# A change to a kernel

A Trainium2 kernel in Tile for eight cores. Each change is traced through the code before it is run; then its result is given, and at the end why.

## The inputs

From the reference program:

~~~python
D_MODEL = 2048
BATCH = 1
SEQ = 512
DEPTH = 1
CHUNK = 64
Q_BLOCK = 128
HEAD_DIM = 128
N_HEADS_DIFF = D_MODEL // 256
DIFF_QK_DIM = HEAD_DIM // 2
N_HEADS_FOX = D_MODEL // 256
WIDTH_DIFF = N_HEADS_DIFF * HEAD_DIM
WIDTH_FOX = N_HEADS_FOX * HEAD_DIM
D_IN_PROJ = 3 * WIDTH_DIFF + 3 * WIDTH_FOX + N_HEADS_FOX
D_FF = 4 * D_MODEL
EPS = 1e-6
OFF_QA = WIDTH_DIFF
OFF_KA = 2 * WIDTH_DIFF
OFF_VA = 3 * WIDTH_DIFF
OFF_QB = 3 * WIDTH_DIFF + WIDTH_FOX
OFF_KB = 3 * WIDTH_DIFF + 2 * WIDTH_FOX
OFF_VB = 3 * WIDTH_DIFF + 3 * WIDTH_FOX
kernel_name = "hybrid_diff_fox_gated_block"
_drawn_inputs = setup_float32
def setup_float32(seed: int = 0) -> dict:
    key = jax.random.key(0)
    ks = jax.random.split(key, 24)
    f32 = jnp.float32
    def dense(k, fan_in, fan_out):
        return jax.random.normal(k, (DEPTH, fan_in, fan_out), f32) * fan_in ** -0.5
    def gain(k, n):
        return 1.0 + 0.05 * jax.random.normal(k, (DEPTH, n), f32)
    def small(k, n, scale=0.01):
        return scale * jax.random.normal(k, (DEPTH, n), f32)
    return {
        "x": jax.random.normal(ks[0], (BATCH, SEQ, D_MODEL), f32),
        "norm_mix": gain(ks[1], D_MODEL),
        "w_in": dense(ks[2], D_MODEL, D_IN_PROJ),
        "b_forget": 2.0 + 0.5 * jax.random.normal(ks[3], (DEPTH, N_HEADS_FOX), f32),
        "qnorm_diff": gain(ks[4], DIFF_QK_DIM),
        "knorm_diff": gain(ks[5], DIFF_QK_DIM),
        "lambda_q1": small(ks[6], DIFF_QK_DIM, 0.1),
        "lambda_k1": small(ks[7], DIFF_QK_DIM, 0.1),
        "lambda_q2": small(ks[8], DIFF_QK_DIM, 0.1),
        "lambda_k2": small(ks[9], DIFF_QK_DIM, 0.1),
        "subln_diff": gain(ks[10], HEAD_DIM),
        "qnorm_fox": gain(ks[11], HEAD_DIM),
        "knorm_fox": gain(ks[12], HEAD_DIM),
        "w_branch_diff": dense(ks[13], WIDTH_DIFF, D_MODEL),
        "w_branch_fox": dense(ks[14], WIDTH_FOX, D_MODEL),
        "w_gate": dense(ks[15], D_MODEL, 2 * D_MODEL),
        "b_gate": small(ks[16], 2 * D_MODEL),
        "w_out": dense(ks[17], D_MODEL, D_MODEL),
        "norm_mlp": gain(ks[18], D_MODEL),
        "w_mlp_up": dense(ks[19], D_MODEL, D_FF),
        "w_mlp_down": dense(ks[20], D_FF, D_MODEL),
    }
def setup_float32(seed=0):
    import zlib
    import numpy as np
    out = dict(_drawn_inputs(seed))
    spreads = {}
    factors = {'qnorm_diff': 3.07,
     'lambda_q1': 132.872,
     'lambda_k2': 166.166,
     'qnorm_fox': 6.37,
     'knorm_fox': 7.322,
     'b_gate': 24.169,
     'lambda_k1': 4.879}
    for name, (base, spread) in spreads.items():
        noise = np.random.default_rng([zlib.crc32(name.encode()), seed]).standard_normal(out[name].shape)
        drawn = base * np.exp(spread * noise) if base else spread * noise
        out[name] = __import__('jax').numpy.asarray(drawn.astype(out[name].dtype))
    for name, factor in factors.items():
        out[name] = (out[name] * factor).astype(out[name].dtype)
    return out
def setup_inputs():
    return {k: jnp.asarray(v).astype(jnp.bfloat16) for k, v in setup_float32(0).items()}
~~~

## The kernel

This version passes the check below.

~~~python
import heapq
from concourse import mybir
import concourse.bass as bass
from concourse.masks import make_identity
ALL = [list(range(8))]
BF = mybir.dt.bfloat16
F32 = mybir.dt.float32
ALU = mybir.AluOpType
AF = mybir.ActivationFunctionType
AX = mybir.AxisListType
EPS = 1e-6
NEG = -1.0e30
SYNC = mybir.DependencyInfo(mybir.DependencyClass.Sync, mybir.DependencyReason.DATA)
def input_shard_spec():
    c = ("core_a", "core_b", "hbm")
    return {
        "x": (None, None, c),
        "norm_mix": (None, c),
        "norm_mlp": (None, c),
        "w_branch_diff": (None, None, c),
        "w_branch_fox": (None, None, c),
        "w_out": (None, None, c),
        "w_mlp_up": (None, None, c),
        "w_mlp_down": (None, c, None),
    }
class Pipe:
    def __init__(self):
        self.now = 0.0
        self.heap = []
        self.n = 0
        self.free = {"A": 0.0, "D": 0.0, "P": 0.0}
    def op(self, e, cost, t):
        self.free[e] = max(self.free[e], t) + cost
        return self.free[e] + 130
    def add(self, gen, ready=None):
        heapq.heappush(self.heap, (self.now if ready is None else ready, self.n, gen))
        self.n += 1
    def step(self, until=None):
        while self.heap and (until is None or self.heap[0][0] <= until):
            ready, _, gen = heapq.heappop(self.heap)
            self.now = max(self.now, ready)
            r = next(gen, None)
            if r is not None:
                self.now += r[0]
                self.add(gen, r[1])
    def mm(self, cost, fn):
        self.step(self.now)
        fn()
        self.now += cost
def kernel(tc, ins, outs):
    nc = tc.nc
    ET = mybir.EngineType
    with (
        tc.manual_schedule(engines={ET.PE, ET.DVE, ET.Activation, ET.Pool, ET.SP}),
        tc.sbuf_pool(name="big", bufs=1) as big,
        tc.sbuf_pool(name="cst", bufs=1) as cst,
        tc.sbuf_pool(name="wk", bufs=1) as wk,
        tc.psum_pool(name="ps", bufs=1) as ps,
    ):
        emit(tc, nc, ins, outs[0], big, cst, wk, ps)
def emit(tc, nc, ins, out, big, cst, wk, ps):
    V, A, P, T, S = nc.vector, nc.scalar, nc.gpsimd, nc.tensor, nc.sync
    def after(inst, earlier):
        tc.add_manual_dep(inst.ins, earlier.ins.name, SYNC, reason="load order")
    w_d = big.tile([128, 16, 385], BF, name="w_d", offset=0)
    w_f = big.tile([128, 16, 384], BF, name="w_f", offset=12320)
    wg = [big.tile([128, 16, 256], BF, name=f"wg{i}", offset=24608 + 8192 * i) for i in range(2)]
    hT = big.tile([128, 8, 2, 512], BF, name="hT", offset=40992)
    orv = [[big.tile([128, 8, 256], BF, name=f"orv{b}{h}", offset=57376 + 4096 * (2 * b + h)) for h in range(2)] for b in range(2)]
    mrv = [[big.tile([128, 8, 256], BF, name=f"mrv{h}{m}", offset=73760 + 4096 * (2 * h + m)) for m in range(2)] for h in range(2)]
    wb = big.tile([128, 16, 256], BF, name="wb", offset=90144)
    wo = big.tile([128, 16, 256], BF, name="wo", offset=98336)
    wu = big.tile([128, 16, 1024], BF, name="wu", offset=106528)
    def psa(nm):
        return ps.tile([128, 512], F32, name=nm, tag="a", bufs=4)
    def pstr(nm):
        return ps.tile([128, 1024], BF, name=nm, tag="tr", bufs=2)
    def pspv(nm):
        return ps.tile([128, 512], F32, name=nm, tag="pv", bufs=2)
    def gather(cc, sem, dst, src, pat="R p f -> S p R f"):
        inc = cc.remote_dma_broadcast_einops(dst, src, remote_sem=sem, repeat=pat)
        cc.wait_inc(sem, inc, acquire=[dst])
    xn = cst.tile([128, 4, 256], BF, name="xn")
    small = cst.tile([128, 2], BF, name="small")
    xsrc = ins["x"][0].rearrange("(t p) c -> p t c", p=128)
    A.dma_start(out=xn[:, 0:2, :], in_=xsrc[:, 0:2, :])
    A.dma_start(out=small[:], in_=ins["norm_mix"][0].rearrange("(k p) -> p k", p=128))
    A.dma_start(out=xn[:, 2:4, :], in_=xsrc[:, 2:4, :])
    pid = nc.sync.partition_id()
    pidv = nc.vector.partition_id()
    wgsrc = ins["w_gate"][0].rearrange("(k p) c -> p k c", p=128)
    def load_gate(b, k0, k1):
        return S.dma_start(out=wg[b][:, k0:k1, :], in_=wgsrc[:, k0:k1, bass.ds(pid * 256 + 2048 * b, 256)])
    load_gate(0, 0, 4)
    load_gate(0, 4, 8)
    wfl = ins["w_in"][0].rearrange("(k p) c -> p k c", p=128)
    S.dma_start(out=w_d[:, :, 384:385], in_=wfl[:, :, bass.ds(pid + 6144, 1)])
    ident = cst.tile([128, 128], BF, name="ident")
    make_identity(nc, ident[:])
    ssr = cst.tile([128, 8, 4], F32, name="ssr")
    c1 = tc.collective(
        replica_groups=ALL,
        shared_outs=[ssr[:], hT[:]] + [o[:] for b in orv for o in b] + [m[:] for h in mrv for m in h],
        sems=13,
    )
    cc = c1.__enter__()
    sems = list(cc.sems)
    ones = cst.tile([128, 128], F32, name="ones")
    P.memset(ones[:], 1.0)
    onesb = cst.tile([128, 128], BF, name="onesb")
    P.memset(onesb[:], 1.0)
    expo = cst.tile([128, 4], F32, name="expo")
    P.memset(expo[:], -0.5)
    E = cst.tile([128, 512], F32, name="E")
    P.iota(E[:], pattern=[[1, 512]], base=-384, channel_multiplier=-1, allow_small_or_imprecise_dtypes=True)
    g1 = cst.tile([128, 2], F32, name="g1")
    V.tensor_copy(out=g1[:], in_=small[:])
    warm = psa("warm")
    def warmup(n):
        for _ in range(n):
            T.matmul(warm[:, 0:128], lhsT=ident[:], rhs=ident[:], start=True, stop=True)
    warmup(12)
    xT = cst.tile([128, 2, 512], BF, name="xT")
    hs = [wk.tile([128, 2, 128], BF, name=f"hs{t}") for t in range(4)]
    ss = cst.tile([128, 4], F32, name="ss")
    junk = wk.tile([128, 256], F32, name="junk")
    pth = [ps.tile([128, 1024], BF, name=f"pth{t}", tag="tr" if t < 2 else "pv", bufs=2) for t in range(4)]
    hops = []
    for t in range(4):
        for k in range(2):
            T.transpose(pth[t][:, k * 128 : (k + 1) * 128], xn[:, t, k * 128 : (k + 1) * 128], ident[:])
        hops.append(V.tensor_tensor(out=hs[t][:], in0=pth[t][:, 0:256].rearrange("p (k f) -> p k f", k=2), in1=g1[:].unsqueeze(2).to_broadcast([128, 2, 128]), op=ALU.mult))
        gather(cc, sems.pop(0), hT[:, :, :, t * 128 : (t + 1) * 128], hs[t][:], "R p k f -> S p R k f")
        sq_last = A.activation(out=junk[:], in_=xn[:, t, :], func=AF.Square, accum_out=ss[:, t : t + 1])
    gather(cc, sems.pop(0), ssr[:], ss[:])
    for t in range(4):
        V.tensor_copy(out=xT[:, :, t * 128 : (t + 1) * 128], in_=pth[t][:, 0:256].rearrange("p (k f) -> p k f", k=2))
    for k0 in (8, 12):
        d = load_gate(0, k0, k0 + 4)
        after(d, hops[0])
    warmup(16)
    chain = []
    def load(o, i, depth=3):
        d = S.dma_start(out=o, in_=i)
        if len(chain) >= depth:
            after(d, chain[-depth])
        chain.append(d)
        return d
    sm2 = cst.tile([128, 12], BF, name="sm2")
    lamv = cst.tile([128, 4, 64], BF, name="lamv")
    def col(name):
        return ins[name][0].rearrange("(p o) -> p o", o=1)
    bgs = ins["b_gate"][0].rearrange("(b k p) -> p b k", p=128, b=2)
    for j, nm in ((0, "qnorm_diff"), (1, "knorm_diff")):
        A.dma_start(out=sm2[0:64, j : j + 1], in_=col(nm))
        A.dma_start(out=sm2[64:128, j : j + 1], in_=col(nm))
    for j, nm in ((2, "qnorm_fox"), (3, "knorm_fox"), (4, "subln_diff")):
        A.dma_start(out=sm2[:, j : j + 1], in_=col(nm))
    for j, nm in enumerate(("lambda_q1", "lambda_k1", "lambda_q2", "lambda_k2")):
        A.dma_start(out=lamv[:, j, :], in_=ins[nm].broadcast_to([128, 64]))
    A.dma_start(out=sm2[:, 6:8], in_=ins["norm_mlp"][0].rearrange("(k p) -> p k", p=128))
    little = [(sm2[:, 5:6], lambda: ins["b_forget"][:, bass.ds(pid, 1)].broadcast_to([128, 1]))]
    for b in range(2):
        little.append((sm2[:, 8 + 2 * b : 10 + 2 * b], lambda b=b: bgs[:, b, bass.ds(pid * 2, 2)]))
    for k0 in range(0, 16, 4):
        for s in range(3):
            d = load(w_d[:, k0 : k0 + 4, s * 128 : (s + 1) * 128], wfl[:, k0 : k0 + 4, bass.ds(pid * 128 + 1024 * s, 128)], depth=5)
            if len(chain) == 1:
                after(d, hops[3])
            if k0 > 0 and little:
                o, i = little.pop(0)
                S.dma_start(out=o, in_=i())
    for k0 in (0, 8):
        for s in range(3):
            load(w_f[:, k0 : k0 + 8, s * 128 : (s + 1) * 128], wfl[:, k0 : k0 + 8, bass.ds(pid * 128 + 3072 + 1024 * s, 128)])
    for k0 in (0, 8):
        d = load_gate(1, k0, k0 + 8)
        after(d, chain[-3])
        chain.append(d)
    load(wb[:, 0:8, :], ins["w_branch_diff"][0].rearrange("(k p) c -> p k c", p=128))
    load(wb[:, 8:16, :], ins["w_branch_fox"][0].rearrange("(k p) c -> p k c", p=128))
    wosrc = ins["w_out"][0].rearrange("(k p) c -> p k c", p=128)
    for k0 in (0, 8):
        load(wo[:, k0 : k0 + 8, :], wosrc[:, k0 : k0 + 8, :])
    wusrc = ins["w_mlp_up"][0].rearrange("(k p) c -> p k c", p=128)
    def load_up(k0):
        return load(wu[:, k0 : k0 + 2, :], wusrc[:, k0 : k0 + 2, :], depth=2)
    for k0 in range(0, 10, 2):
        load_up(k0)
    M = cst.tile([128, 128], BF, name="M")
    P.memset(M[:], 0.0)
    P.affine_select(out=M[:], in_=M[:], pattern=[[-1, 128]], compare_op=ALU.is_ge, fill=NEG, base=0, channel_multiplier=1)
    U = cst.tile([128, 128], F32, name="U")
    P.memset(U[:], -1.0)
    P.affine_select(out=U[:], in_=U[:], pattern=[[1, 128]], compare_op=ALU.is_ge, fill=0.0, base=0, channel_multiplier=-1)
    sl8 = cst.tile([128, 8], F32, name="sl8")
    for h in range(8):
        P.memset(sl8[:, h : h + 1], 2.0 ** -(h + 1))
    nsl = cst.tile([128, 1], F32, name="nsl")
    V.tensor_copy(out=nsl[:], in_=sl8[:, bass.ds(pidv, 1)])
    A.activation(out=E[:], in_=E[:], func=AF.Abs, scale=nsl[:])
    V.tensor_scalar(out=E[:], in0=E[:], scalar1=-1.0, scalar2=None, op0=ALU.mult)
    V.memset(E[0:64, 448:512], NEG)
    vx = cst.tile([128, 4], F32, name="vx")
    V.tensor_reduce(out=vx[:], in_=ssr[:].rearrange("p r t -> p t r"), axis=AX.X, op=ALU.add)
    V.tensor_scalar(out=vx[:], in0=vx[:], scalar1=1.0 / 2048, scalar2=EPS, op0=ALU.mult, op1=ALU.add)
    r1 = cst.tile([128, 4], F32, name="r1")
    P.tensor_tensor(out=r1[:], in0=vx[:], in1=expo[:], op=ALU.pow)
    evx = cst.tile([128, 4], F32, name="evx")
    V.tensor_scalar(out=evx[:], in0=vx[:], scalar1=EPS, scalar2=None, op0=ALU.mult)
    rhb = cst.tile([128, 4], BF, name="rhb")
    V.tensor_copy(out=rhb[:], in_=r1[:])
    rlo = cst.tile([128, 4], F32, name="rlo")
    V.tensor_tensor(out=rlo[:], in0=r1[:], in1=rhb[:], op=ALU.subtract)
    rd = wk.tile([128, 2, 4, 128], BF, name="rd", tag="rd", bufs=1)
    for j, r in enumerate((rhb, rlo)):
        V.tensor_tensor(out=rd[:, j], in0=ident[:].unsqueeze(1).to_broadcast([128, 4, 128]), in1=r[:].unsqueeze(2).to_broadcast([128, 4, 128]), op=ALU.mult)
    R1 = cst.tile([128, 512], F32, name="R1")
    gz = [cst.tile([128, 2, 2, 256], F32, name=f"gz{m}") for m in range(2)]
    def gate_evac(b, m, pg):
        V.tensor_tensor(out=gz[m][:, :, b, :], in0=pg[:].rearrange("p (h f) -> p h f", h=2), in1=R1[:].rearrange("p (h f) -> p h f", h=2), op=ALU.mult)
    pg = [psa(f"pgd{m}") for m in range(2)]
    for t in range(4):
        for k0, k1 in ((0, 8), (8, 16)) if t == 0 else ((0, 16),):
            for m in range(2):
                for k in range(k0, k1):
                    T.matmul(pg[m][:, t * 128 : (t + 1) * 128], lhsT=wg[0][:, k, m * 128 : (m + 1) * 128], rhs=hT[:, k // 2, k % 2, t * 128 : (t + 1) * 128], start=(k == 0), stop=(k == 15))
    pR = pspv("pR")
    for j in range(2):
        T.matmul(pR[:], lhsT=onesb[:], rhs=rd[:, j].rearrange("p t f -> p (t f)"), start=(j == 0), stop=(j == 1))
    A.copy(out=R1[:], in_=pR[:])
    for m in range(2):
        gate_evac(0, m, pg[m])
    sf = cst.tile([128, 12], F32, name="sf")
    V.tensor_copy(out=sf[:], in_=sm2[:])
    gq = cst.tile([128, 2], F32, name="gq")
    V.tensor_scalar(out=gq[:, 0:1], in0=sf[:, 0:1], scalar1=sf[:, 1:2], scalar2=64.0**-0.5, op0=ALU.mult, op1=ALU.mult)
    V.tensor_scalar(out=gq[:, 1:2], in0=sf[:, 2:3], scalar1=sf[:, 3:4], scalar2=128.0**-0.5, op0=ALU.mult, op1=ALU.mult)
    gsub = cst.tile([128, 1], F32, name="gsub")
    V.tensor_scalar(out=gsub[:], in0=sf[:, 4:5], scalar1=0.8, scalar2=None, op0=ALU.mult)
    hb = cst.tile([128, 4], F32, name="hb")
    V.tensor_scalar(out=hb[:], in0=sf[:, 8:12], scalar1=0.5, scalar2=None, op0=ALU.mult)
    lsum = cst.tile([128, 2], F32, name="lsum")
    ljunk = wk.tile([128, 64], F32, name="ljunk")
    for j in range(2):
        V.tensor_tensor_reduce(out=ljunk[:], in0=lamv[:, 2 * j, :], in1=lamv[:, 2 * j + 1, :], scale=1.0, scalar=0.0, op0=ALU.mult, op1=ALU.add, accum_out=lsum[:, j : j + 1])
    lexp = cst.tile([128, 2], F32, name="lexp")
    A.activation(out=lexp[:], in_=lsum[:], func=AF.Exp)
    neglam = cst.tile([128, 1], F32, name="neglam")
    V.tensor_scalar(out=neglam[:], in0=lexp[:, 1:2], scalar1=lexp[:, 0:1], scalar2=-0.2, op0=ALU.subtract, op1=ALU.add)
    kT = [cst.tile([128, 512], BF, name=f"kT{b}") for b in range(2)]
    vv = [[cst.tile([128, 128], BF, name=f"v{b}{t}") for t in range(4)] for b in range(2)]
    os_ = [[cst.tile([128, 256], BF, name=f"os{b}{h}") for h in range(2)] for b in range(2)]
    cb = cst.tile([128, 512], F32, name="cb")
    osem = {(b, h): sems.pop(0) for b in range(2) for h in range(2)}
    def softmax(lg, bias, n, p, s):
        nl = wk.tile([128, 512], F32, name="nl", bufs=2)
        nm = wk.tile([128, 1], F32, name="nm", bufs=4)
        V.tensor_tensor_reduce(out=nl[:, 0:n], in0=lg, in1=bias, scale=-1.0, scalar=3.0e38, op0=ALU.add, op1=ALU.min, accum_out=nm[:])
        A.activation(out=p, in_=nl[:, 0:n], func=AF.Exp, bias=nm[:], scale=-1.0, accum_out=s)
    y = cst.tile([128, 4], F32, name="y")
    cb_done = []
    pv = [1, 1]
    def forget():
        ya = wk.tile([128, 4], F32, name="ya")
        A.activation(out=ya[:], in_=y[:], func=AF.Abs)
        A.activation(out=ya[:], in_=ya[:], func=AF.Exp, scale=-1.0)
        A.activation(out=ya[:], in_=ya[:], func=AF.Ln, bias=1.0)
        lf = wk.tile([128, 4], F32, name="lf")
        V.scalar_tensor_tensor(out=lf[:], in0=y[:], scalar=0.0, in1=ya[:], op0=ALU.min, op1=ALU.subtract)
        nx = wk.tile([128, 4], F32, name="nx")
        V.memset(nx[:, 0:1], 0.0)
        for t in range(1, 4):
            V.tensor_tensor(out=nx[:, t : t + 1], in0=nx[:, t - 1 : t], in1=lf[:, t - 1 : t], op=ALU.subtract)
        ul = wk.tile([128, 512], F32, name="ul", tag="rd", bufs=1)
        for t in range(4):
            V.tensor_scalar(out=ul[:, t * 128 : (t + 1) * 128], in0=U[:], scalar1=lf[:, t : t + 1], scalar2=nx[:, t : t + 1], op0=ALU.mult, op1=ALU.add)
        x = pipe.op("A", 1600, pipe.op("A", 200, pipe.now))
        x = pipe.op("D", 1500, x)
        pipe.free["A"] += 1280
        yield 0, x + 40
        while not pv:
            yield 0, pipe.now + 200
        pc = pspv("pcum")
        T.matmul(pc[:], lhsT=ones[:], rhs=ul[:], start=True, stop=True)
        A.copy(out=cb[:], in_=pc[:])
        pipe.op("A", 480, pipe.now + 1200)
        cb_done.append(1)
        yield 1050, pipe.now
    def attention(b, t, pq):
        n = (t + 1) * 128
        ns, w = (4, 64) if b == 0 else (2, 128)
        sq = wk.tile([128, 256], F32, name="sq", bufs=2)
        A.activation(out=sq[:], in_=pq[:, 0:256], func=AF.Square, scale=float(w) ** -0.5)
        A.activation(out=vv[b][t][:], in_=pq[:, 256:384], func=AF.Copy, scale=r1[:, t : t + 1])
        if b == 0:
            V.tensor_scalar(out=y[:, t : t + 1], in0=pq[:, 384:385], scalar1=r1[:, t : t + 1], scalar2=sf[:, 5:6], op0=ALU.mult, op1=ALU.add)
        s4 = wk.tile([128, 4], F32, name="s4", bufs=6)
        V.tensor_reduce(out=s4[:, 0:ns], in_=sq[:].rearrange("p (s w) -> p s w", s=ns), axis=AX.X, op=ALU.add)
        V.tensor_scalar(out=s4[:, 0:ns], in0=s4[:, 0:ns], scalar1=evx[:, t : t + 1], scalar2=None, op0=ALU.add)
        rs = wk.tile([128, 4], F32, name="rs", bufs=6)
        P.tensor_tensor(out=rs[:, 0:ns], in0=s4[:, 0:ns], in1=expo[:, 0:ns], op=ALU.pow)
        x = pipe.op("A", 260, pipe.now + 190)
        pipe.op("A", 250, x)
        if b == 0:
            pipe.op("D", 190, pipe.now + 190)
        x = pipe.op("D", 130, pipe.op("D", 340, x))
        yield 0, pipe.op("P", 350 + 160 * ns, x)
        qk = wk.tile([128, 256], BF, name="qk", bufs=3)
        V.tensor_tensor(out=qk[:].rearrange("p (s w) -> p s w", s=ns), in0=pq[:, 0:256].rearrange("p (s w) -> p s w", s=ns), in1=rs[:, 0:ns].unsqueeze(2).to_broadcast([128, ns, w]), op=ALU.mult)
        yield 0, pipe.op("D", 340, pipe.now) + 40
        pt = pstr(f"ptq{b}{t}")
        for j in range(2):
            T.transpose(pt[:, j * 128 : (j + 1) * 128], qk[:, j * 128 : (j + 1) * 128], ident[:])
        qT = wk.tile([128, 128], BF, name="qT", bufs=3)
        V.tensor_scalar(out=qT[:], in0=pt[:, 0:128], scalar1=gq[:, b : b + 1], scalar2=None, op0=ALU.mult)
        A.copy(out=kT[b][:, t * 128 : (t + 1) * 128], in_=pt[:, 128:256])
        x = pipe.now + 330
        yield 130, max(pipe.op("D", 190, x), pipe.op("A", 160, x)) + 40
        while b == 1 and not cb_done:
            yield 0, pipe.now + 300
        s = wk.tile([128, 2], F32, name="s", bufs=6)
        rc = wk.tile([128, 2], F32, name="rc", bufs=6)
        if b == 0:
            p = wk.tile([128, 2, 512], BF, name="p", bufs=2)
            for i in range(2):
                lg = psa(f"lg{t}{i}")
                T.matmul(lg[:, 0:n], lhsT=qT[64 * i : 64 * i + 64, :], rhs=kT[0][64 * i : 64 * i + 64, 0:n], start=True, stop=True)
                softmax(lg[:, 0:n], E[:, 384 - 128 * t : 512], n, p[:, i, 0:n], s[:, i : i + 1])
            x = pipe.now
            for i in range(2):
                x = max(x, pipe.now + (i + 1) * n / 1.95) + 190
                x = pipe.op("D", 90 + 1.04 * n, x)
                x2 = pipe.op("A", 280 + 0.83 * n, x)
                x = pipe.now
            yield 2 * n / 1.95, x2
            V.reciprocal(out=rc[:], in_=s[:])
            c = wk.tile([128, 1], F32, name="c", bufs=6)
            V.tensor_scalar(out=c[:], in0=rc[:, 1:2], scalar1=s[:, 0:1], scalar2=neglam[:], op0=ALU.mult, op1=ALU.mult)
            pc = wk.tile([128, 512], BF, name="pc", bufs=2)
            V.scalar_tensor_tensor(out=pc[:, 0:n], in0=p[:, 1, 0:n], scalar=c[:], in1=p[:, 0, 0:n], op0=ALU.mult, op1=ALU.add)
            yield 0, pipe.op("D", 530 + 1.04 * n, pipe.now) + 40
        else:
            pc = wk.tile([128, 512], BF, name="pf", bufs=2)
            lg = psa(f"lf{t}")
            T.matmul(lg[:, 0:n], lhsT=qT[:], rhs=kT[1][:, 0:n], start=True, stop=False)
            T.matmul(lg[:, n - 128 : n], lhsT=ident[:], rhs=M[:], start=False, stop=True)
            softmax(lg[:, 0:n], cb[:, 0:n], n, pc[:, 0:n], s[:, 0:1])
            x = pipe.op("A", 280 + 0.83 * n, pipe.op("D", 90 + 1.04 * n, pipe.now + n / 1.95 + 260))
            yield n / 1.95 + 66, x + 40
            V.reciprocal(out=rc[:, 0:1], in_=s[:, 0:1])
            pipe.op("D", 80, pipe.now)
        pt = pstr(f"ptp{b}{t}")
        for j in range(t + 1):
            T.transpose(pt[:, j * 128 : (j + 1) * 128], pc[:, j * 128 : (j + 1) * 128], ident[:])
        pT = wk.tile([128, 512], BF, name="pT", bufs=2)
        if b == 0:
            A.copy(out=pT[:, 0:n], in_=pt[:, 0:n])
        else:
            V.tensor_copy(out=pT[:, 0:n], in_=pt[:, 0:n])
        x = pipe.now + n / 1.95 + 190
        yield n / 1.95, pipe.op("A", 60 + 0.83 * n, x) + 40 if b == 0 else pipe.op("D", 70 + 0.55 * n, x) + 40
        while not pv:
            yield 0, pipe.now + 200
        pv.pop()
        po = pspv(f"po{b}{t}")
        for j in range(t + 1):
            T.matmul(po[:, 0:128], lhsT=pT[:, j * 128 : (j + 1) * 128], rhs=vv[b][j][:], start=(j == 0), stop=(j == t))
        on = wk.tile([128, 128], BF, name="on", bufs=3)
        if b == 0:
            o2 = wk.tile([128, 128], F32, name="o2", bufs=2)
            so = wk.tile([128, 1], F32, name="so", bufs=6)
            A.activation(out=o2[:], in_=po[:, 0:128], func=AF.Square, scale=rc[:, 0:1], accum_out=so[:])
            V.tensor_scalar(out=so[:], in0=so[:], scalar1=1.0 / 128, scalar2=EPS, op0=ALU.mult, op1=ALU.add)
            ro = wk.tile([128, 1], F32, name="ro", bufs=6)
            P.tensor_tensor(out=ro[:], in0=so[:], in1=expo[:, 0:1], op=ALU.pow)
            x = pipe.op("A", 340, pipe.now + n / 1.95 + 190)
            yield n / 1.95, pipe.op("P", 510, pipe.op("D", 70, x))
            V.tensor_scalar(out=on[:], in0=po[:, 0:128], scalar1=ro[:], scalar2=rc[:, 0:1], op0=ALU.mult, op1=ALU.mult)
            yield 0, pipe.op("D", 320, pipe.now) + 40
        else:
            V.tensor_scalar(out=on[:], in0=po[:, 0:128], scalar1=rc[:, 0:1], scalar2=None, op0=ALU.mult)
            yield n / 1.95, pipe.op("D", 260, pipe.now + n / 1.95 + 190) + 40
        pv.append(1)
        pt = pstr(f"pto{b}{t}")
        T.transpose(pt[:, 0:128], on[:], ident[:])
        dst = os_[b][t // 2][:, (t % 2) * 128 : (t % 2) * 128 + 128]
        if b == 0:
            V.tensor_scalar(out=dst, in0=pt[:, 0:128], scalar1=gsub[:], scalar2=None, op0=ALU.mult)
        else:
            last_o = V.tensor_copy(out=dst, in_=pt[:, 0:128])
        x = pipe.op("D", 190, pipe.now + 260)
        if t % 2 == 1:
            pipe.op("P", 50, x)
            gather(cc, osem[b, t // 2], orv[b][t // 2][:], os_[b][t // 2][:])
        if b == 1 and t == 3:
            for k0 in range(10, 16, 2):
                d = load_up(k0)
                if k0 == 10:
                    after(d, last_o)
            tanhs()
        yield 66, pipe.now
    def tanhs():
        for m in range(2):
            for b in range(2):
                if b == 0 or gf_done[m]:
                    tanh(b, m)
        tanhs_on.append(1)
    def tanh(b, m):
        g = gz[m][:, :, b, :]
        A.activation(out=g, in_=g, func=AF.Tanh, bias=hb[:, 2 * b + m : 2 * b + m + 1], scale=0.5)
    tanhs_on = []
    gf_done = [False, False]
    pipe = Pipe()
    for pair in range(2):
        pq = [psa(f"pqd{2 * pair + i}") for i in range(2)]
        for k in range(16):
            for i in range(2):
                t = 2 * pair + i
                pipe.mm(198, lambda: T.matmul(pq[i][:, 0:385], lhsT=hT[:, k // 2, k % 2, t * 128 : (t + 1) * 128], rhs=w_d[:, k, :], start=(k == 0), stop=(k == 15)))
        for i in range(2):
            pipe.add(attention(0, 2 * pair + i, pq[i]))
        if pair == 1:
            pipe.add(forget(), pipe.now + 600)
    for t in range(4):
        pq = psa(f"pqf{t}")
        for k in range(16):
            pipe.mm(197, lambda: T.matmul(pq[:, 0:384], lhsT=hT[:, k // 2, k % 2, t * 128 : (t + 1) * 128], rhs=w_f[:, k, :], start=(k == 0), stop=(k == 15)))
        pipe.add(attention(1, t, pq))
    for m in range(2):
        pgf = psa(f"pgf{m}")
        for k in range(16):
            pipe.mm(263, lambda: T.matmul(pgf[:], lhsT=wg[1][:, k, m * 128 : (m + 1) * 128], rhs=hT[:, k // 2, k % 2, :], start=(k == 0), stop=(k == 15)))
        gate_evac(1, m, pgf)
        pipe.op("D", 600, pipe.now + 190)
        gf_done[m] = True
        if tanhs_on:
            tanh(1, m)
    ms = [[wk.tile([128, 256], BF, name=f"ms{h}{m}") for m in range(2)] for h in range(2)]
    pb = {}
    def branch(h, m, b):
        if b == 0:
            pb[h, m] = psa(f"pb{h}{m}")
        for k in range(8):
            pipe.mm(131, lambda: T.matmul(pb[h, m][:, b * 256 : (b + 1) * 256], lhsT=wb[:, 8 * b + k, m * 128 : (m + 1) * 128], rhs=orv[b][h][:, k, :], start=(k == 0), stop=(k == 7)))
    for h in range(2):
        for m in range(2):
            branch(h, m, 0)
    pipe.step()
    for h in range(2):
        for m in range(2):
            branch(h, m, 1)
            gm = big.tile([128, 512], F32, name=f"gm{h}{m}", offset=32800 + 2048 * m)
            V.scalar_tensor_tensor(out=gm[:], in0=gz[m][:, h, :, :].rearrange("p b f -> p (b f)"), scalar=1.0, in1=pb[h, m][:], op0=ALU.add, op1=ALU.mult)
            V.tensor_tensor(out=ms[h][m][:], in0=gm[:, 0:256], in1=gm[:, 256:512], op=ALU.add)
            gather(cc, sems.pop(0), mrv[h][m][:], ms[h][m][:])
    c1.__exit__(None, None, None)
    xrv = [[big.tile([128, 8, 256], BF, name=f"xrv{h}{m}", offset=40992 + 4096 * (2 * h + m)) for m in range(2)] for h in range(2)]
    ssr2 = cst.tile([128, 8, 4], F32, name="ssr2")
    c2 = tc.collective(replica_groups=ALL, shared_outs=[x[:] for h in xrv for x in h] + [ssr2[:]], sems=5)
    cc = c2.__enter__()
    sems = list(cc.sems)
    x2T = cst.tile([128, 2, 512], BF, name="x2T")
    sq2 = big.tile([128, 2, 512], BF, name="sq2", offset=94240)
    xs = [[wk.tile([128, 256], BF, name=f"xs{h}{m}") for m in range(2)] for h in range(2)]
    for h in range(2):
        pw = [psa(f"pw{h}{m}") for m in range(2)]
        for mk in range(2):
            for m in range(2):
                for k in range(8):
                    T.matmul(pw[m][:, 0:256], lhsT=wo[:, 2 * k + mk, m * 128 : (m + 1) * 128], rhs=mrv[h][mk][:, k, :], start=(mk == 0 and k == 0), stop=(mk == 1 and k == 7))
        for m in range(2):
            po = pw[m]
            x2 = x2T[:, m, h * 256 : (h + 1) * 256]
            V.scalar_tensor_tensor(out=x2, in0=po[:, 0:256], scalar=0.5, in1=xT[:, m, h * 256 : (h + 1) * 256], op0=ALU.mult, op1=ALU.add)
            V.tensor_scalar(out=xs[h][m][:], in0=x2, scalar1=sf[:, 6 + m : 7 + m], scalar2=None, op0=ALU.mult)
            gather(cc, sems.pop(0), xrv[h][m][:], xs[h][m][:])
            A.activation(out=sq2[:, m, h * 256 : (h + 1) * 256], in_=x2, func=AF.Square)
    u = big.tile([128, 8, 512], BF, name="u", offset=32800)
    wdn = [big.tile([128, 2048], BF, name=f"wdn{k}", offset=4096 * k if k < 6 else 24608 + 4096 * (k - 6)) for k in range(8)]
    wdsrc = ins["w_mlp_down"][0].rearrange("(k p) c -> p k c", p=128)
    ss2 = cst.tile([128, 4], F32, name="ss2")
    xsel = [wk.tile([128, 2, 2048], BF, name="xsel0"), big.tile([128, 2, 2048], BF, name="xsel1", offset=98336)]
    for x in xsel:
        P.memset(x[:], 0.0)
    v2 = cst.tile([128, 4], F32, name="v2")
    r2 = cst.tile([128, 4], F32, name="r2")
    for h in range(2):
        for mp in range(4):
            pu = psa(f"pu{h}{mp}")
            for j in range(2):
                m = 2 * mp + j
                for mk in range(2):
                    for k in range(8):
                        mm = T.matmul(pu[:, j * 256 : (j + 1) * 256], lhsT=wu[:, 2 * k + mk, m * 128 : (m + 1) * 128], rhs=xrv[h][mk][:, k, :], start=(mk == 0 and k == 0), stop=(mk == 1 and k == 7))
            rl = big.tile([128, 2, 256], F32, name=f"rl{h}{mp}", offset=90144 + 2048 * (mp % 2))
            A.activation(out=rl[:], in_=pu[:].rearrange("p (j f) -> p j f", j=2), func=AF.Relu)
            V.tensor_tensor(out=u[:, 2 * mp : 2 * mp + 2, h * 256 : (h + 1) * 256], in0=rl[:], in1=rl[:], op=ALU.mult)
            if h == 0 and mp == 1:
                for k in range(8):
                    d = load(wdn[k][:], wdsrc[:, k, :])
                    if k == 0:
                        after(d, mm)
                pss = pspv("pss")
                for t in range(4):
                    for m in range(2):
                        T.matmul(pss[:, t : t + 1], lhsT=sq2[:, m, t * 128 : (t + 1) * 128], rhs=onesb[:, 0:1], start=(m == 0), stop=(m == 1))
                V.tensor_copy(out=ss2[:], in_=pss[:, 0:4])
                gather(cc, sems.pop(0), ssr2[:], ss2[:])
                c2.__exit__(None, None, None)
            if h == 1 and mp == 1:
                V.tensor_reduce(out=v2[:], in_=ssr2[:].rearrange("p r t -> p t r"), axis=AX.X, op=ALU.add)
                V.tensor_scalar(out=v2[:], in0=v2[:], scalar1=1.0 / 2048, scalar2=EPS, op0=ALU.mult, op1=ALU.add)
                V.reciprocal(out=r2[:], in_=v2[:])
            if h == 1 and mp in (1, 2):
                for t in (2 * mp - 2, 2 * mp - 1):
                    pt = pstr(f"ptn{t}")
                    for m in range(2):
                        T.transpose(pt[:, m * 128 : (m + 1) * 128], x2T[:, m, t * 128 : (t + 1) * 128], ident[:])
                    V.tensor_scalar(out=xsel[t // 2][:, t % 2, bass.ds(pidv * 256, 256)], in0=pt[:, 0:256], scalar1=v2[:, t : t + 1], scalar2=None, op0=ALU.mult)
    pieces = [(t, q, q + 2) for t in range(3) for q in (0, 2)] + [(3, 0, 2), (3, 2, 3), (3, 3, 4)]
    np_ = len(pieces)
    arv, frv = [], []
    for i, (t, q0, q1) in enumerate(pieces):
        w = 64 * (q1 - q0)
        off = 4096 * t + 1024 * q0
        arv.append(big.tile([128, 8, w], BF, name=f"arv{i}", offset=57376 + off))
        frv.append(big.tile([128, 8, w], BF, name=f"frv{i}", offset=73760 + off))
    with tc.collective(replica_groups=ALL, shared_outs=[a[:] for a in arv] + [f[:] for f in frv], sems=2 * np_) as cc:
        sems = list(cc.sems)
        def finish(i):
            t, q0, q1 = pieces[i]
            w = 64 * (q1 - q0)
            fs = wk.tile([128, w], BF, name=f"fs{i}")
            if t < 3:
                pr = wk.tile([128, 128], F32, name="acc", bufs=2)
                V.tensor_reduce(out=pr[:], in_=arv[i][:].rearrange("p r f -> p f r"), axis=AX.X, op=ALU.add)
            else:
                pr = pspv(f"pr{i}")
                for r in range(8):
                    T.matmul(pr[:, 0:w], lhsT=ident[:], rhs=arv[i][:, r, :], start=(r == 0), stop=(r == 7))
            V.tensor_scalar(out=fs[:], in0=pr[:, 0:w], scalar1=r2[:, t : t + 1], scalar2=None, op0=ALU.mult)
            gather(cc, sems.pop(0), frv[i][:], fs[:])
            S.dma_start(out=out[0, t * 128 : (t + 1) * 128, 512 * q0 : 512 * q1].rearrange("p (r f) -> p r f", r=8), in_=frv[i][:])
        for i, (t, q0, q1) in enumerate(pieces):
            w = 64 * (q1 - q0)
            part = big.tile([128, 8, w], BF, name=f"part{i}", offset=90144 + 4096 * (t % 2) + 1024 * q0)
            flat = part[:].rearrange("p r f -> p (r f)")
            for q in range(q0, q1):
                pd = psa(f"pd{t}{q}")
                for k in range(8):
                    T.matmul(pd[:], lhsT=u[:, k, t * 128 : (t + 1) * 128], rhs=wdn[k][:, q * 512 : (q + 1) * 512], start=(k == 0), stop=(k == 7))
                V.tensor_tensor(out=flat[:, 512 * (q - q0) : 512 * (q - q0) + 512], in0=pd[:], in1=xsel[t // 2][:, t % 2, q * 512 : (q + 1) * 512], op=ALU.add)
            sem = sems.pop(0)
            inc = cc.remote_dma_broadcast_einops(arv[i][:], part[:], remote_sem=sem, rearrange="R p S f -> S p R f")
            cc.wait_inc(sem, inc, acquire=[arv[i][:]])
            if i > 0:
                finish(i - 1)
        finish(np_ - 1)
~~~

## The check

Each version is built for the chip and then run in the instruction-level simulator with its race detector on. The run must end, and the outputs must be finite and agree with the reference within bounds. A version can fail by a data race, a semaphore race, a deadlock, NaN or inf, wrong values, a read of memory that it has not written, or a refusal by the build. The simulator fills memory that was never written with NaN and refuses most reads of bytes that still belong to an earlier tile. Tile gives a tile its slot at its first write; tiles of one tag take their slots in the order in which the code first writes them, while other ready work may be reordered; a deadlock over slots is found when the kernel is built.

## Change 1, to the kernel above

~~~diff
--- before.py
+++ after.py
@@ -93,8 +93,8 @@
         return S.dma_start(out=wg[b][:, k0:k1, :], in_=wgsrc[:, k0:k1, bass.ds(pid * 256 + 2048 * b, 256)])
     load_gate(0, 0, 4)
     load_gate(0, 4, 8)
+    load_gate(0, 8, 16)
     wfl = ins["w_in"][0].rearrange("(k p) c -> p k c", p=128)
-    S.dma_start(out=w_d[:, :, 384:385], in_=wfl[:, :, bass.ds(pid + 6144, 1)])
     ident = cst.tile([128, 128], BF, name="ident")
     make_identity(nc, ident[:])
     ssr = cst.tile([128, 8, 4], F32, name="ssr")
@@ -135,9 +135,6 @@
     gather(cc, sems.pop(0), ssr[:], ss[:])
     for t in range(4):
         V.tensor_copy(out=xT[:, :, t * 128 : (t + 1) * 128], in_=pth[t][:, 0:256].rearrange("p (k f) -> p k f", k=2))
-    for k0 in (8, 12):
-        d = load_gate(0, k0, k0 + 4)
-        after(d, hops[0])
     warmup(16)
     chain = []
     def load(o, i, depth=3):
@@ -151,25 +148,26 @@
     def col(name):
         return ins[name][0].rearrange("(p o) -> p o", o=1)
     bgs = ins["b_gate"][0].rearrange("(b k p) -> p b k", p=128, b=2)
+    little = [(sm2[:, 5:6], lambda: ins["b_forget"][:, bass.ds(pid, 1)].broadcast_to([128, 1]))]
     for j, nm in ((0, "qnorm_diff"), (1, "knorm_diff")):
-        A.dma_start(out=sm2[0:64, j : j + 1], in_=col(nm))
-        A.dma_start(out=sm2[64:128, j : j + 1], in_=col(nm))
+        little.append((sm2[0:64, j : j + 1], lambda nm=nm: col(nm)))
+        little.append((sm2[64:128, j : j + 1], lambda nm=nm: col(nm)))
+    for j, nm in enumerate(("lambda_q1", "lambda_k1", "lambda_q2", "lambda_k2")):
+        little.append((lamv[:, j, :], lambda nm=nm: ins[nm].broadcast_to([128, 64])))
     for j, nm in ((2, "qnorm_fox"), (3, "knorm_fox"), (4, "subln_diff")):
-        A.dma_start(out=sm2[:, j : j + 1], in_=col(nm))
-    for j, nm in enumerate(("lambda_q1", "lambda_k1", "lambda_q2", "lambda_k2")):
-        A.dma_start(out=lamv[:, j, :], in_=ins[nm].broadcast_to([128, 64]))
-    A.dma_start(out=sm2[:, 6:8], in_=ins["norm_mlp"][0].rearrange("(k p) -> p k", p=128))
-    little = [(sm2[:, 5:6], lambda: ins["b_forget"][:, bass.ds(pid, 1)].broadcast_to([128, 1]))]
+        little.append((sm2[:, j : j + 1], lambda nm=nm: col(nm)))
+    little.append((sm2[:, 6:8], lambda: ins["norm_mlp"][0].rearrange("(k p) -> p k", p=128)))
     for b in range(2):
         little.append((sm2[:, 8 + 2 * b : 10 + 2 * b], lambda b=b: bgs[:, b, bass.ds(pid * 2, 2)]))
+    d = load(w_d[:, :, 384:385], wfl[:, :, bass.ds(pid + 6144, 1)])
+    after(d, hops[3])
     for k0 in range(0, 16, 4):
         for s in range(3):
-            d = load(w_d[:, k0 : k0 + 4, s * 128 : (s + 1) * 128], wfl[:, k0 : k0 + 4, bass.ds(pid * 128 + 1024 * s, 128)], depth=5)
-            if len(chain) == 1:
-                after(d, hops[3])
-            if k0 > 0 and little:
-                o, i = little.pop(0)
-                S.dma_start(out=o, in_=i())
+            load(w_d[:, k0 : k0 + 4, s * 128 : (s + 1) * 128], wfl[:, k0 : k0 + 4, bass.ds(pid * 128 + 1024 * s, 128)], depth=3)
+            o, i = little.pop(0)
+            S.dma_start(out=o, in_=i())
+    for o, i in little:
+        S.dma_start(out=o, in_=i())
     for k0 in (0, 8):
         for s in range(3):
             load(w_f[:, k0 : k0 + 8, s * 128 : (s + 1) * 128], wfl[:, k0 : k0 + 8, bass.ds(pid * 128 + 3072 + 1024 * s, 128)])
@@ -216,7 +214,7 @@
     for j, r in enumerate((rhb, rlo)):
         V.tensor_tensor(out=rd[:, j], in0=ident[:].unsqueeze(1).to_broadcast([128, 4, 128]), in1=r[:].unsqueeze(2).to_broadcast([128, 4, 128]), op=ALU.mult)
     R1 = cst.tile([128, 512], F32, name="R1")
-    gz = [cst.tile([128, 2, 2, 256], F32, name=f"gz{m}") for m in range(2)]
+    gz = [big.tile([128, 2, 2, 256], F32, name=f"gz{m}", offset=139296 + 4096 * m) for m in range(2)]
     def gate_evac(b, m, pg):
         V.tensor_tensor(out=gz[m][:, :, b, :], in0=pg[:].rearrange("p (h f) -> p h f", h=2), in1=R1[:].rearrange("p (h f) -> p h f", h=2), op=ALU.mult)
     pg = [psa(f"pgd{m}") for m in range(2)]
@@ -254,7 +252,7 @@
     cb = cst.tile([128, 512], F32, name="cb")
     osem = {(b, h): sems.pop(0) for b in range(2) for h in range(2)}
     def softmax(lg, bias, n, p, s):
-        nl = wk.tile([128, 512], F32, name="nl", bufs=2)
+        nl = wk.tile([128, 512], F32, name="nl", bufs=3)
         nm = wk.tile([128, 1], F32, name="nm", bufs=4)
         V.tensor_tensor_reduce(out=nl[:, 0:n], in0=lg, in1=bias, scale=-1.0, scalar=3.0e38, op0=ALU.add, op1=ALU.min, accum_out=nm[:])
         A.activation(out=p, in_=nl[:, 0:n], func=AF.Exp, bias=nm[:], scale=-1.0, accum_out=s)
@@ -274,9 +272,9 @@
             V.tensor_tensor(out=nx[:, t : t + 1], in0=nx[:, t - 1 : t], in1=lf[:, t - 1 : t], op=ALU.subtract)
         ul = wk.tile([128, 512], F32, name="ul", tag="rd", bufs=1)
         for t in range(4):
-            V.tensor_scalar(out=ul[:, t * 128 : (t + 1) * 128], in0=U[:], scalar1=lf[:, t : t + 1], scalar2=nx[:, t : t + 1], op0=ALU.mult, op1=ALU.add)
+            P.tensor_scalar(out=ul[:, t * 128 : (t + 1) * 128], in0=U[:], scalar1=lf[:, t : t + 1], scalar2=nx[:, t : t + 1], op0=ALU.mult, op1=ALU.add)
         x = pipe.op("A", 1600, pipe.op("A", 200, pipe.now))
-        x = pipe.op("D", 1500, x)
+        x = pipe.op("P", 1600, pipe.op("D", 700, x))
         pipe.free["A"] += 1280
         yield 0, x + 40
         while not pv:
@@ -294,7 +292,7 @@
         A.activation(out=sq[:], in_=pq[:, 0:256], func=AF.Square, scale=float(w) ** -0.5)
         A.activation(out=vv[b][t][:], in_=pq[:, 256:384], func=AF.Copy, scale=r1[:, t : t + 1])
         if b == 0:
-            V.tensor_scalar(out=y[:, t : t + 1], in0=pq[:, 384:385], scalar1=r1[:, t : t + 1], scalar2=sf[:, 5:6], op0=ALU.mult, op1=ALU.add)
+            A.activation(out=y[:, t : t + 1], in_=pq[:, 384:385], func=AF.Identity, scale=r1[:, t : t + 1], bias=sf[:, 5:6])
         s4 = wk.tile([128, 4], F32, name="s4", bufs=6)
         V.tensor_reduce(out=s4[:, 0:ns], in_=sq[:].rearrange("p (s w) -> p s w", s=ns), axis=AX.X, op=ALU.add)
         V.tensor_scalar(out=s4[:, 0:ns], in0=s4[:, 0:ns], scalar1=evx[:, t : t + 1], scalar2=None, op0=ALU.add)
@@ -303,7 +301,7 @@
         x = pipe.op("A", 260, pipe.now + 190)
         pipe.op("A", 250, x)
         if b == 0:
-            pipe.op("D", 190, pipe.now + 190)
+            pipe.op("A", 100, pipe.now + 190)
         x = pipe.op("D", 130, pipe.op("D", 340, x))
         yield 0, pipe.op("P", 350 + 160 * ns, x)
         qk = wk.tile([128, 256], BF, name="qk", bufs=3)
@@ -322,7 +320,7 @@
         s = wk.tile([128, 2], F32, name="s", bufs=6)
         rc = wk.tile([128, 2], F32, name="rc", bufs=6)
         if b == 0:
-            p = wk.tile([128, 2, 512], BF, name="p", bufs=2)
+            p = wk.tile([128, 2, 512], BF, name="p", bufs=3)
             for i in range(2):
                 lg = psa(f"lg{t}{i}")
                 T.matmul(lg[:, 0:n], lhsT=qT[64 * i : 64 * i + 64, :], rhs=kT[0][64 * i : 64 * i + 64, 0:n], start=True, stop=True)
@@ -337,11 +335,11 @@
             V.reciprocal(out=rc[:], in_=s[:])
             c = wk.tile([128, 1], F32, name="c", bufs=6)
             V.tensor_scalar(out=c[:], in0=rc[:, 1:2], scalar1=s[:, 0:1], scalar2=neglam[:], op0=ALU.mult, op1=ALU.mult)
-            pc = wk.tile([128, 512], BF, name="pc", bufs=2)
+            pc = wk.tile([128, 512], BF, name="pc", bufs=3)
             V.scalar_tensor_tensor(out=pc[:, 0:n], in0=p[:, 1, 0:n], scalar=c[:], in1=p[:, 0, 0:n], op0=ALU.mult, op1=ALU.add)
             yield 0, pipe.op("D", 530 + 1.04 * n, pipe.now) + 40
         else:
-            pc = wk.tile([128, 512], BF, name="pf", bufs=2)
+            pc = wk.tile([128, 512], BF, name="pf", bufs=3)
             lg = psa(f"lf{t}")
             T.matmul(lg[:, 0:n], lhsT=qT[:], rhs=kT[1][:, 0:n], start=True, stop=False)
             T.matmul(lg[:, n - 128 : n], lhsT=ident[:], rhs=M[:], start=False, stop=True)
@@ -353,7 +351,7 @@
         pt = pstr(f"ptp{b}{t}")
         for j in range(t + 1):
             T.transpose(pt[:, j * 128 : (j + 1) * 128], pc[:, j * 128 : (j + 1) * 128], ident[:])
-        pT = wk.tile([128, 512], BF, name="pT", bufs=2)
+        pT = wk.tile([128, 512], BF, name="pT", bufs=3)
         if b == 0:
             A.copy(out=pT[:, 0:n], in_=pt[:, 0:n])
         else:
@@ -379,17 +377,17 @@
             V.tensor_scalar(out=on[:], in0=po[:, 0:128], scalar1=ro[:], scalar2=rc[:, 0:1], op0=ALU.mult, op1=ALU.mult)
             yield 0, pipe.op("D", 320, pipe.now) + 40
         else:
-            V.tensor_scalar(out=on[:], in0=po[:, 0:128], scalar1=rc[:, 0:1], scalar2=None, op0=ALU.mult)
-            yield n / 1.95, pipe.op("D", 260, pipe.now + n / 1.95 + 190) + 40
+            A.activation(out=on[:], in_=po[:, 0:128], func=AF.Copy, scale=rc[:, 0:1])
+            yield n / 1.95, pipe.op("A", 200, pipe.now + n / 1.95 + 190) + 40
         pv.append(1)
         pt = pstr(f"pto{b}{t}")
         T.transpose(pt[:, 0:128], on[:], ident[:])
         dst = os_[b][t // 2][:, (t % 2) * 128 : (t % 2) * 128 + 128]
         if b == 0:
-            V.tensor_scalar(out=dst, in0=pt[:, 0:128], scalar1=gsub[:], scalar2=None, op0=ALU.mult)
+            A.activation(out=dst, in_=pt[:, 0:128], func=AF.Copy, scale=gsub[:])
         else:
             last_o = V.tensor_copy(out=dst, in_=pt[:, 0:128])
-        x = pipe.op("D", 190, pipe.now + 260)
+        x = pipe.op("D" if b else "A", 190, pipe.now + 260)
         if t % 2 == 1:
             pipe.op("P", 50, x)
             gather(cc, osem[b, t // 2], orv[b][t // 2][:], os_[b][t // 2][:])
@@ -480,7 +478,7 @@
     wdn = [big.tile([128, 2048], BF, name=f"wdn{k}", offset=4096 * k if k < 6 else 24608 + 4096 * (k - 6)) for k in range(8)]
     wdsrc = ins["w_mlp_down"][0].rearrange("(k p) c -> p k c", p=128)
     ss2 = cst.tile([128, 4], F32, name="ss2")
-    xsel = [wk.tile([128, 2, 2048], BF, name="xsel0"), big.tile([128, 2, 2048], BF, name="xsel1", offset=98336)]
+    xsel = [big.tile([128, 2, 2048], BF, name="xsel0", offset=139296), big.tile([128, 2, 2048], BF, name="xsel1", offset=98336)]
     for x in xsel:
         P.memset(x[:], 0.0)
     v2 = cst.tile([128, 4], F32, name="v2")
@@ -518,19 +516,20 @@
                     for m in range(2):
                         T.transpose(pt[:, m * 128 : (m + 1) * 128], x2T[:, m, t * 128 : (t + 1) * 128], ident[:])
                     V.tensor_scalar(out=xsel[t // 2][:, t % 2, bass.ds(pidv * 256, 256)], in0=pt[:, 0:256], scalar1=v2[:, t : t + 1], scalar2=None, op0=ALU.mult)
-    pieces = [(t, q, q + 2) for t in range(3) for q in (0, 2)] + [(3, 0, 2), (3, 2, 3), (3, 3, 4)]
+    pieces = [(t, q, q + 2) for t in range(3) for q in (0, 2)] + [(3, 0, 2), (3, 2, 3), (3, 3, 3.5), (3, 3.5, 4)]
     np_ = len(pieces)
     arv, frv = [], []
     for i, (t, q0, q1) in enumerate(pieces):
-        w = 64 * (q1 - q0)
-        off = 4096 * t + 1024 * q0
+        w = int(64 * (q1 - q0))
+        off = 4096 * t + int(1024 * q0)
         arv.append(big.tile([128, 8, w], BF, name=f"arv{i}", offset=57376 + off))
         frv.append(big.tile([128, 8, w], BF, name=f"frv{i}", offset=73760 + off))
     with tc.collective(replica_groups=ALL, shared_outs=[a[:] for a in arv] + [f[:] for f in frv], sems=2 * np_) as cc:
         sems = list(cc.sems)
+        evac = {}
         def finish(i):
             t, q0, q1 = pieces[i]
-            w = 64 * (q1 - q0)
+            w = int(64 * (q1 - q0))
             fs = wk.tile([128, w], BF, name=f"fs{i}")
             if t < 3:
                 pr = wk.tile([128, 128], F32, name="acc", bufs=2)
@@ -541,19 +540,35 @@
                     T.matmul(pr[:, 0:w], lhsT=ident[:], rhs=arv[i][:, r, :], start=(r == 0), stop=(r == 7))
             V.tensor_scalar(out=fs[:], in0=pr[:, 0:w], scalar1=r2[:, t : t + 1], scalar2=None, op0=ALU.mult)
             gather(cc, sems.pop(0), frv[i][:], fs[:])
-            S.dma_start(out=out[0, t * 128 : (t + 1) * 128, 512 * q0 : 512 * q1].rearrange("p (r f) -> p r f", r=8), in_=frv[i][:])
-        for i, (t, q0, q1) in enumerate(pieces):
-            w = 64 * (q1 - q0)
-            part = big.tile([128, 8, w], BF, name=f"part{i}", offset=90144 + 4096 * (t % 2) + 1024 * q0)
+            if i < np_ - 4:
+                store(i)
+        def store(i):
+            t, q0, q1 = pieces[i]
+            return S.dma_start(out=out[0, t * 128 : (t + 1) * 128, int(512 * q0) : int(512 * q1)].rearrange("p (r f) -> p r f", r=8), in_=frv[i][:])
+        def send(i):
+            t, q0, q1 = pieces[i]
+            w = int(64 * (q1 - q0))
+            part = big.tile([128, 8, w], BF, name=f"part{i}", offset=90144 + 4096 * (t % 2) + int(1024 * q0))
             flat = part[:].rearrange("p r f -> p (r f)")
-            for q in range(q0, q1):
+            q = q0
+            while q < q1:
+                n = int(512 * min(1, q1 - q))
+                c = int(512 * q)
                 pd = psa(f"pd{t}{q}")
                 for k in range(8):
-                    T.matmul(pd[:], lhsT=u[:, k, t * 128 : (t + 1) * 128], rhs=wdn[k][:, q * 512 : (q + 1) * 512], start=(k == 0), stop=(k == 7))
-                V.tensor_tensor(out=flat[:, 512 * (q - q0) : 512 * (q - q0) + 512], in0=pd[:], in1=xsel[t // 2][:, t % 2, q * 512 : (q + 1) * 512], op=ALU.add)
+                    T.matmul(pd[:, 0:n], lhsT=u[:, k, t * 128 : (t + 1) * 128], rhs=wdn[k][:, c : c + n], start=(k == 0), stop=(k == 7))
+                o = c - int(512 * q0)
+                evac[i] = V.tensor_tensor(out=flat[:, o : o + n], in0=pd[:, 0:n], in1=xsel[t // 2][:, t % 2, c : c + n], op=ALU.add)
+                q += 1
             sem = sems.pop(0)
             inc = cc.remote_dma_broadcast_einops(arv[i][:], part[:], remote_sem=sem, rearrange="R p S f -> S p R f")
             cc.wait_inc(sem, inc, acquire=[arv[i][:]])
-            if i > 0:
+        for i in range(np_):
+            send(i)
+            if 0 < i < np_ - 2:
                 finish(i - 1)
-        finish(np_ - 1)
+        for i in range(np_ - 3, np_):
+            finish(i)
+            if i == np_ - 3:
+                after(store(i - 1), evac[np_ - 1])
+            store(i)
~~~

### Trace

1. The hunks, in order.
- Gate 0: k 8..16 is loaded in one DMA at the start. The two later loads that waited on `hops[0]` go, and the early `w_d` column 384 load goes.
- Small vectors: they move from the A queue into the `little` list on SP. `w_d[:, :, 384:385]` becomes the first entry of `chain`, after `hops[3]`. The `w_d` depth goes from 5 to 3.
- `gz` moves from `cst` to `big` at 139296 and 143392.
- `nl`, `p`, `pc`, `pf` and `pT` go to 3 buffers.
- `ul` moves from V to P. `y`, the fox `on` and the diff `dst` move to A. The costs in `Pipe` change with them.
- `xsel0` moves from `wk` to `big` at 139296.
- The last piece is cut into (3,3,3.5) and (3,3.5,4). `send`, `finish` and `store` are separated and reordered.

2. Early loads. `load_gate(0, 8, 16)` fills k 8..15, so with 0..4 and 4..8 all 16 rows of `wg[0]` are written before the `pgd` matmuls. `hops` is still filled, and `hops[3]` exists at `after(d, hops[3])`. `load` is defined above its first use for column 384. Chain by hand: entry 0 is the column; entries 1 and 2 have no chain wait; entry 3 waits on entry 0; entry 4 on entry 1. Each waits only on an older DMA, and entry 0 waits on a V operation that needs `xn` and `small`, both loaded on A. No cycle.

3. Is each small vector still loaded once? `little` holds 1 + 4 + 4 + 3 + 1 + 2 = 15 entries. The loop has 4 x 3 = 12 trips and pops 12, never from an empty list; the tail loop issues the other 3. `nm=nm` and `b=b` bind the loop values, and `col(nm)` uses that binding. Columns 0..11 of `sm2` and all four rows of `lamv` are written before `V.tensor_copy(out=sf[:], in_=sm2[:])`. These DMAs sit on SP behind `w_d` loads that need no later compute, so V waiting for them cannot close a loop.

4. Column 384 and columns 0..383 of `w_d` are written by different DMAs, but the bytes are disjoint, and `rhs=w_d[:, k, :]` comes after all of them.

5. Space. `gz` is 2 x 2 x 256 x 4 = 4096 bytes each. `wu` ends at 106528 + 32768 = 139296, so `gz` takes 139296..147488 and overlaps nothing before it. `xsel0` is 2 x 2048 x 2 = 8192, the same range. `big` grows 8192; `cst` loses 8192; `wk` loses 8192 and gains 2048 + 2048 + 1024 + 1024 + 1024 = 7168, plus one more `fs` tile. The total does not grow meaningfully.

6. Can the memset of `xsel0` hit a live `gz`? The last readers are the four `V.scalar_tensor_tensor(out=gm[:], in0=gz[m]...)`, all written before `P.memset(x[:], 0.0)`. The overlap is in one pool, so the memset takes the bytes after those reads release them. The readers do not depend on that Pool instruction. Closed.

7. New engine operands. `P.tensor_scalar` reads `U`, `lf` and `nx` and writes `ul`, all fp32 SBUF; GpSimd touches no PSUM here. `y` on A reads PSUM `pq` with fp32 pointers `r1` and `sf[:, 5:6]`; the Trainium skill's ScalarE page allows [128,1] scale and bias, and out = scale*in + bias is the old value. `on` and `dst` use Copy with a pointer scale, reading fp32 and bf16 PSUM into SBUF; the PSUM page lets ScalarE read any dtype. `gsub` is already 0.8 times the gain, so the values stand.

8. Does `forget` read `y` before it is written? `y` is written in the first step of each diff attention, queued at `now`; `forget` is queued at `now + 600`, so all four columns are written earlier in emission. Its V and P operations follow in data order.

9. The emission order shifts because `Pipe` costs change. The bump on "P" in `forget` (200 + 1600 + 700 + 1600 plus latencies) may hold `qk` of the fox tiles and `ro` of the diff tiles back. Could PSUM tag "a" (4 slots) run dry? A `pq` lives across steps until `qk`; `lg` and `lf` are consumed in the step that makes them. At the end of pair 1 two `pqd` wait plus `pqf0` accumulates: 3, with one slot free for `lg`. In the fox phase one new `pqf` appears per 16 x 197 = 3152 ns of matmul, and a `qk` wait is shorter than two of those on the modelled costs. So the count stays within 4.

10. `qT` (3 buffers) is held while fox waits for `cb_done`. `cb_done` moves about 900 ns later, less than one fox tile's matmuls. `pT`, `pc` and `p` have more buffers. `po` is guarded by the two `pv` tokens, and `pcum` is written and evacuated in one step with a token free.

11. Could tile 3 overtake tile 2, so that `gather` reads a half of `os_` not yet written? Inside a pair the queues of the model are monotone and tile 2 has the smaller n. Only the 200 ns polling on `pv` could swap them, if both polled at one release. The `forget` bump makes a token stay out longer, so this remains a possibility that needs a full simulation of the heap. `kT` is written before that polling and stays in order.

12. Pieces: 6 + 4 = 10. Piece 8: w = int(64 * 0.5) = 32, `off` = 12288 + 3072, 512 bytes. Piece 9: 12288 + 3584 + 512 = 16384, so `arv` ends at 73760, where `frv` starts, and `frv` ends at 90144. `part9` sits at 94240 + 3584 and ends at 98336, where `xsel1` starts. In `send(8)`, q = 3, n = 256, c = 1536, o = 0; then q = 4 and the loop ends. In `send(9)`, q = 3.5, n = 256, c = 1792, o = 0. For (0,0,2): c = 0 and 512, o = 0 and 512. Float values reach only `min`, names and `int`; all slices are integers.

13. Column meaning: part column r*32 + f goes to core r; `store` writes 1536..1792 and 1792..2048 as 8 x 32. This agrees with `frv` [128, 8, 32].

14. Semaphores: 2 x 10 = 20; ten `send` and ten `finish` pop one each. Calls: `finish` 0..6 run in the loop at i = 1..7, then 7, 8, 9. `store` 0..5 run inside `finish` (i < 6), then 6 at i = 7, then 7, 8, 9. Each output piece is stored once, after its `wait_inc` with `acquire`.

15. `after(store(6), evac[9])`: `evac[9]` was set by `send(9)` and needs PE, `wdn` and `xsel1`, none of them behind SP store 6. PE order is the matmuls of `send(8)` and `send(9)`, then `pr7`. `pr6` to `pr9` use two `pv` slots, each freed by the V read in the same `finish`. No core waits for a gather that another core holds behind it.

16. Weighing. Space, operand legality, load counts, piece arithmetic and semaphore counts close. The riskiest new access is `xsel0` over `gz`, closed by the `gm` reads preceding the memset. The one open possibility is a changed emission order around `pv`, which no printed line shows happening. The forecast is a pass.

Verdict before the run: it passes the check (chance of passing: 80 in 100).

### Result

The version read memory that it had not written, or went out of bounds.

~~~text
concourse.bass_interp.WorkerFailure: Worker process crashed during simulation: 1 (exit code 1), 2 (exit code 1), 3 (exit code 1), 4 (exit code 1), 5 (exit code 1), 6 (exit code 1), 7 (exit code 1), 8 (exit code 1)
Worker 1 raised RuntimeError: Attempt to read data for sbuf tensor os10_476 (id: 73) accessed memory that's partially uninitialized
(The other workers' errors are in this exception's `raised`, and on stderr.)
~~~

## Trying a fix

Step 11 found it, for tiles 3 and 2. `os10` is `os_[1][0]`, the fox tiles 0 and 1: the `gather` tied to `t % 2 == 1` is emitted before tile 0 fills columns 0..127. The repair must count both halves, whichever finishes last.

~~~diff
--- before.py
+++ after.py
@@ -252,4 +252,5 @@
     cb = cst.tile([128, 512], F32, name="cb")
     osem = {(b, h): sems.pop(0) for b in range(2) for h in range(2)}
+    odone = {(b, h): [] for b in range(2) for h in range(2)}
     def softmax(lg, bias, n, p, s):
         nl = wk.tile([128, 512], F32, name="nl", bufs=3)
@@ -391,4 +392,6 @@
         if t % 2 == 1:
             pipe.op("P", 50, x)
+        odone[b, t // 2].append(t)
+        if len(odone[b, t // 2]) == 2:
             gather(cc, osem[b, t // 2], orv[b][t // 2][:], os_[b][t // 2][:])
         if b == 1 and t == 3:
~~~

Each gather now follows both writes of its tile in the code, for all four halves, and is still emitted once. The `Pipe` calls stay, so every other instruction keeps its order, which already built. `branch` on the fox halves comes after `pipe.step()`, so both gathers precede it. What remains is a fault hidden behind the crash, in the late `store` order or in `xsel0` over `gz`; neither shows one by reading. Chance of passing: 85 in 100.

The patched version passed the check.

The run confirms that every half of `os_` is complete before its gather reads it; the patched version was not run on a chip. The patch cures the fault: a send now waits for its second half, whichever tile that is, and no part of the change is given up. The `P` cost stays booked at the odd tile, and `if b == 1 and t == 3:` still assumes that tile 3 is last, which affects only when the last `load_up` calls and `tanhs()` are issued.

## Why change 1 failed

The deciding rule is that dependencies are traced from the accesses already emitted: the gather's read waits only for writes emitted before it, and emission follows `Pipe`'s heap, not `t`.

The likely swap is at a poll: a tile refused by `while b == 1 and not cb_done` sleeps 300, one refused by `while not pv` sleeps 200, and a later tile arriving meanwhile goes first. The change moved the costs: `forget` books "D" 700 then "P" 1600 where "D" 1500 stood, 930 later with the extra 130, and `on` moved to "A". Which poll swapped them is not shown.

The kernel before the change has the same parity test; it passed, so there the costs kept tile 0 ahead. A chip would be harmed: the push would send stale bytes, and tile 0's later write would not be resent.

The trace in hindsight. Step 11 asked the right question but looked at tiles 3 and 2 and wrote "Only the 200 ns polling on `pv` could swap them". It left out `while b == 1 and not cb_done: yield 0, pipe.now + 300`, which can hold fox tiles, while step 10 had just moved `cb_done` about 900 later. It also left the heap unsimulated, and step 16 still called it "The one open possibility" but forecast a pass, on the ground that "no printed line shows happening".

The costs are all printed, so `Pipe` could be stepped by hand for fox tiles 0 and 1. Short of that, a `gather` guarded by `t % 2 == 1` had no code that ensured the even tile came first.

Step 8's order claim for `y` and the counts in steps 3, 5, 12 and 14 hold on recount. The patched version leaves those parts unchanged.

To carry over. When a change alters the costs of a build-time model that orders emission by heap, check each send guarded by an index rather than a count of finished parts: either the guard counts the finished parts, or the heap must be stepped, through every polling yield too, for the tiles that share a buffer.
